# A change to a kernel

A Trainium2 kernel in raw Bass. Each change is traced through the code before it is run; then its result is given, and at the end why.

## The inputs

From the reference program:

~~~python
D_MODEL = 1024
BATCH = 1
SEQ = 512
DEPTH = 1
GRID_W = 64
CTX_LEN = 256
N_Q_HEADS = 8
N_KV_HEADS = 2
HEAD_DIM = 64
GROUP = N_Q_HEADS // N_KV_HEADS
ATTN_DIM = N_Q_HEADS * HEAD_DIM
KV_DIM = N_KV_HEADS * HEAD_DIM
CONV_DIM = D_MODEL - ATTN_DIM
MIX_DIM = ATTN_DIM + CONV_DIM
CONV_K = 3
OFF_K = ATTN_DIM
OFF_V = OFF_K + KV_DIM
OFF_B = OFF_V + KV_DIM
OFF_C = OFF_B + CONV_DIM
OFF_U = OFF_C + CONV_DIM
MIX_IN_DIM = OFF_U + CONV_DIM
D_FF = 2816
N_MOD = 9
ROPE_THETA = 10000.0
Q_BLOCK = 128
ATTN_SCALE = HEAD_DIM ** -0.5
EPS = 1e-6
CHUNK = 64
N_META = 16
DN_HEADS = 8
DN_DK = 128
DN_DV = 256
DN_CONV = 4
DN_QK = DN_HEADS * DN_DK
DN_V = DN_HEADS * DN_DV
SB_HEADS = 8
SB_DH = 128
SB_W = SB_HEADS * SB_DH
SB_BLOCK = 128
D_FF_2 = -(-8 * D_MODEL // (3 * 256)) * 256
PROJ_WIDTH = 2 * DN_QK + 2 * DN_V + 2 * DN_HEADS + 3 * SB_W + 2 * D_MODEL
RMS_EPS = 1e-6
L2_EPS = 1e-6
_drawn_inputs = setup_inputs
def setup_inputs(seed=0):
    out = dict(first_inputs(seed))
    for name, value in second_inputs(seed + 1).items():
        if name != "x":
            out[name + "_2"] = value
    return out
def setup_inputs(seed=0):
    import zlib
    import numpy as np
    out = dict(_drawn_inputs(seed))
    spreads = {}
    factors = {'norm_ffn1': 5.793,
     'q_norm': 8.0,
     'k_norm': 8.0,
     'attn_out_norm': 4.316,
     'conv_out_norm': 4.358,
     'norm_ffn2': 6.478,
     'norm_mix_gain_2': 4.062,
     'dn_out_norm_gain_2': 8.0,
     'sb_q_norm_gain_2': 27.492,
     'sb_k_norm_gain_2': 26.957,
     'norm_ffn_gain_2': 12.953}
    for name, (base, spread) in spreads.items():
        noise = np.random.default_rng([zlib.crc32(name.encode()), seed]).standard_normal(out[name].shape)
        drawn = base * np.exp(spread * noise) if base else spread * noise
        out[name] = __import__('jax').numpy.asarray(drawn.astype(out[name].dtype))
    for name, factor in factors.items():
        out[name] = (out[name] * factor).astype(out[name].dtype)
    return out
~~~

## The kernel

This version passes the check below. Parts that the changes do not touch are left out, as marked.

~~~python
from contextlib import ExitStack
import concourse.bass as bass
from concourse import mybir
BASE = 16512
TOP = 229344
P = 128
F32 = mybir.dt.float32
F32R = mybir.dt.float32r
ALU = mybir.AluOpType
ACT = mybir.ActivationFunctionType
AX = mybir.AxisListType
D = 1024
KT = 8
TX = 512
TC = 256
T1 = TX + TC
T2 = 528
NH = 8
FF = 22
# ... lines 20 to 44 left out
SIZES = [P] * 4 + [16]
# ... lines 46 to 71 left out
def delta_order():
    first = products("w_proj", [1 + j for j in range(4)] + [7 + j for j in range(4)] + [5, 6])
# ... lines 74 to 160 left out
DELTA = delta_order()
# ... lines 162 to 170 stand in the diff
    def ada(j):
        plan.extend(("w_ada", 8 * j + i, 8, False) for i in range(8))
# ... lines 173 to 205 left out
    for n, (name, i, nt, parts) in enumerate(plan):
# ... lines 207 to 217 left out
PLAN = unit_plan()
RAW, PARTS = 3, 4
UNIT = {u[:2]: n for n, u in enumerate(PLAN)}
SPLITS = [n for n, u in enumerate(PLAN) if u[3]]
SPLIT = {n: m for m, n in enumerate(SPLITS)}
ADA = {n: a for a, n in enumerate(n for n, u in enumerate(PLAN) if not u[3] and u[1] // 8 not in (2, 3, 4))}
# ... lines 224 to 229 stand in the diff
           (split_of("w_proj", 1), split_of("w_o2", 0))]
LOW = ["pool" if any(a <= m < b for a, b in _POOLED) else "dve" for m in range(len(SPLITS))]
# ... lines 232 to 234 left out
        self.order, self.last, self.held, self.of = list(banks), {}, {}, {}
    def use(self, name, sem, value, keep=False):
        bank = self.order.pop(0)
        self.of[name] = (bank, self.last.get(bank))
        self.last[bank] = (sem, value)
        if keep:
            self.held[name] = bank
        else:
            self.order.append(bank)
# ... lines 244 to 247 left out
class Line:
# ... lines 249 to 252 left out
        self.before = None
        self.table = None
    def wait_ge(self, sem, value):
        if value > self.met.get(sem.name, 0):
            self.met[sem.name] = value
            self.e.wait_ge(sem, value)
    def own(self):
        if self.before is not None:
            self.wait_ge(*self.before)
    def then_inc(self, instruction, sem):
        instruction.then_inc(sem, 1)
        self.sent[sem.name] = self.sent.get(sem.name, 0) + 1
        self.before = (sem, self.sent[sem.name])
# ... lines 266 to 273 left out
    def copy(self, out, in_, sem):
        self.act(out, in_, ACT.Copy, sem)
    def tt(self, out, a, b, op, sem):
        self.own()
        self.then_inc(self.e.tensor_tensor(out, a, b, op), sem)
    def ts(self, out, a, s1, s2, op0, op1, sem):
        self.own()
        if s2 is None:
            self.then_inc(self.e.tensor_scalar(out, a, s1, None, op0), sem)
        else:
            self.then_inc(self.e.tensor_scalar(out, a, s1, s2, op0, op1), sem)
    def stt(self, out, a, s, b, op0, op1, sem):
        self.own()
        self.then_inc(self.e.scalar_tensor_tensor(out=out, in0=a, scalar=s, in1=b, op0=op0, op1=op1), sem)
# ... lines 288 to 290 left out
class Signals:
# ... lines 292 to 310 stand in the diff
        self.q_raw, self.q_sq, self.q_mm, self.q_ln, self.q_v, self.q_exp = (
            new("q_raw"), new("q_sq"), new("q_mm"), new("q_ln"), new("q_v"), new("q_exp"))
# ... lines 313 to 317 left out
        self.conv_in, self.conv_u, self.conv = new("conv_in"), new("conv_u"), new("conv")
        self.dg_dve, self.dg_act, self.gate_turn, self.gate_col = (
# ... lines 320 to 327 stand in the diff
            new("p_pair"), new("p_u"), new("p_turn"), new("p_ut"), new("p_level"))
        self.p_x, self.p_xc, self.p_um, self.p_us = new("p_x"), new("p_xc"), new("p_um"), new("p_us")
        self.p_vt, self.p_vs, self.p_qg, self.p_kg = new("p_vt"), new("p_vs"), new("p_qg"), new("p_kg")
        self.s_k, self.s_r, self.s_v, self.s_vc, self.s_d, self.s_o, self.s_s, self.s_oc = (
            new("s_k"), new("s_r"), new("s_v"), new("s_vc"), new("s_d"), new("s_o"), new("s_s"), new("s_oc"))
        self.n_sq, self.n_mm, self.n_ln, self.n_v, self.n_exp, self.n_step, self.n_z, self.n_hi, self.n_lo = (
# ... lines 334 to 342 stand in the diff
        self.pv, self.oc, self.oc_hi, self.oc_lo, self.sb_branch = (
            new("pv"), new("oc"), new("oc_hi"), new("oc_lo"), new("sb_branch"))
        self.sig, self.gated = new("sig"), new("gated")
        self.mix_add, self.final, self.o2_add = new("mix_add"), new("final"), new("o2_add")
class Mem:
    def __init__(self, nc, at):
        self.nc, self.at = nc, at
    def put(self, name, shape, dt=F32):
        n = 4
        for d in shape[1:]:
            n *= d
        t = self.nc.alloc_sbuf_tensor_at(name, shape, dt, offset=self.at)
        self.at += (n + 31) // 32 * 32
        assert self.at <= TOP, (name, self.at - TOP)
        return t
class Tiles:
    def __init__(self, nc):
        mem = Mem(nc, BASE)
        self.small = mem.put("small", [P, NSMALL])
        self.const = mem.put("const", [P, NCONST])
        self.raw = [mem.put(f"w_raw{i}", [P, 8, P]) for i in range(RAW)]
        self.hi = [mem.put(f"w_hi{i}", [P, 8, P], F32R) for i in range(PARTS)]
        self.lo = [mem.put(f"w_lo{i}", [P, 8, P], F32R) for i in range(PARTS)]
        self.M = mem.put("M", [P, 9, KT, 2])
        self.AM = mem.put("AM", [P, 3, KT, 2])
        self.GM = mem.put("GM", [P, 2, KT, 2])
# ... lines 369 to 371 left out
        high = low + 2 * 4 * TX * 4 + 512
        mem = Mem(nc, high)
        self.xh = mem.put("x1h", [P, KT, T1], F32R)
        self.xl = mem.put("x1l", [P, KT, T1], F32R)
        after_xn = mem.at
        self.X = mem.put("X", [P, KT, T1])
# ... lines 378 to 383 stand in the diff
        self.row = mem.put("row", [2, 2, 512])
        t = Mem(nc, low)
# ... lines 386 to 388 left out
        self.const1 = mem.put("const1", [P, NCONST1])
# ... lines 390 to 432 left out
        self.S = mem.put("S", [P, 2 * P])
# ... lines 434 to 441 left out
        mem.at = self.fs_at
# ... lines 443 to 456 left out
    def c1(self, name):
        a, n = CONST1[name]
# ... lines 459 to 464 stand in the diff
US = [0, 3, 6, 9, 11, 13, 14]
XC = [0, 2, 4, 6, 7, 8, 9]
# ... lines 467 to 473 stand in the diff
RAW_AT = {u: n + 1 for n, u in enumerate(ev[2] for ev in DELTA + STICK
# ... lines 475 to 479 left out
class Banks:
    def __init__(self, s):
# ... lines 482 to 489 stand in the diff
        r.use(("ada", 5, 1), s.ada_row, 12)
        r.use(("adaturn", 5), s.ada_m, 6)
# ... lines 492 to 556 left out
    def ada(self, r, s, j):
        r.use(("ada", j, 0), s.ada_row, 2 * j + 1)
        r.use(("ada", j, 1), s.ada_row, 2 * j + 2)
        r.use(("adaturn", j), s.ada_m, j + 1)
# ... lines 561 to 674 left out
def tensor(e, s, t, B, ps):
    w = Line(e)
    cs = t.cs
    def bank_of(name):
        bank, before = B.of[name]
        if before is not None:
            w.wait_ge(*before)
# ... lines 682 to 684 left out
    def quantum(name, i, k, xh, xl, cols, ready=None, first=0):
        m = split_of(name, i)
        nt = PLAN[SPLITS[m]][2]
        hi, lo = t.hi[m % PARTS], t.lo[m % PARTS]
        if k == 0:
            w.wait_ge(s.high, m + 1)
            low_of(m)
        out = pair(ps, bank_of(("p", m)))
        kk = (k + first) % nt
        if ready is not None:
            w.wait_ge(ready[0], ready[2] + kk + 1)
            w.wait_ge(ready[1], ready[2] + kk + 1)
        for j, (c0, n) in enumerate(cols):
            for p, (a, x) in enumerate(((hi, xh), (hi, xl), (lo, xh))):
                ins = e.matmul(out[:, 512 * j:512 * j + n], a[:, kk, :], x[:, kk, c0:c0 + n],
                               start=k == 0 and p == 0, stop=k == nt - 1 and p == 2)
        if k == nt - 1:
            w.then_inc(ins, s.product)
    def product(name, i, xh, xl, cols, ready=None, first=0):
        for k in range(PLAN[UNIT[name, i]][2]):
            quantum(name, i, k, xh, xl, cols, ready, first)
    def ada_units(j, u):
        bank = pair(ps, bank_of(("ada", j, u)))
# ... lines 708 to 715 stand in the diff
            w.then_inc(ins, s.ada)
    def ada_sum(j, u):
# ... lines 718 to 721 left out
            ins = e.matmul(bank[0:2, 0:512], t.pick[:, 2 * v:2 * v + 2], t.ada_acc[:, u, v, :], start=v == 0, stop=v == 1)
# ... lines 723 to 728 stand in the diff
                              cs("ident", 2, 2))
        w.then_inc(ins, s.ada_turn)
    def ada(j):
        ada_units(j, 0)
        ada_units(j, 1)
        ada_turn(j)
# ... lines 735 to 741 stand in the diff
    def total_direct(occ, sq, tiles, cols):
# ... lines 743 to 749 left out
    def ffn(n, xh, xl, hh, hl, cols, occ):
# ... lines 751 to 759 stand in the diff
                    ada_turn(ADA_TURNS[f])
                if n == 1 and f == 0:
                    ada_turn(8)
# ... lines 763 to 770 stand in the diff
    ada_units(5, 1)
    ada_turn(5)
    ada_units(6, 0)
    ada_units(6, 1)
    for ev in QKV:
# ... lines 776 to 781 left out
        elif ev[0] == "ones":
            i = ev[1]
            out = pair(ps, bank_of(ev))
            w.wait_ge(s.const1, 16)
# ... lines 786 to 804 left out
    for ev in ATTENTION:
# ... lines 806 to 834 left out
        elif ev[0] == "mm":
            m = split_of("w_mix_in", ev[2])
            if ev[3] == 0:
                w.wait_ge(s.high, m + 1)
# ... lines 839 to 841 left out
            hi, lo = t.hi[m % PARTS], t.lo[m % PARTS]
            for p, (a, x) in enumerate(((hi, t.xh), (hi, t.xl), (lo, t.xh))):
                ins = e.matmul(out, a[:, k, :], x[:, k, 0:TX], start=k == 0 and p == 0, stop=k == KT - 1 and p == 2)
            if k == KT - 1:
                w.then_inc(ins, s.product)
# ... lines 847 to 853 left out
    for k in range(KT):
        m = split_of("w_mix_out", k)
        if k == 0:
            w.wait_ge(s.high, m + 1)
            low_of(m)
            for kk in (4, 5, 6, 7, 0, 1, 2, 3):
                at = 16 + (kk - 4 if kk >= 4 else kk + 4) + 1
                w.wait_ge(s.mod_hi, at)
                w.wait_ge(s.mod_lo, at)
                out = pair(ps, bank_of(("p", m)))
                hi, lo = t.hi[m % PARTS], t.lo[m % PARTS]
# ... lines 865 to 888 left out
        for i, (r, (c0, n)) in enumerate(((0, COLS2[0]), (0, COLS2[1]), (32, COLS2[0]), (32, COLS2[1]))):
# ... lines 890 to 896 left out
        for c0, n, C in WIDE:
# ... lines 898 to 904 left out
    def turn(h):
        UT = t.UT[h % 2]
        for i, (c0, n, C) in enumerate(WIDE):
# ... lines 908 to 914 left out
        for i, (c0, n, C) in enumerate(WIDE[:XC[lv] - XC[lv - 1]]):
# ... lines 916 to 928 left out
        c0, n, C = WIDE[0 if i in (0, 1, 3) else 1]
# ... lines 930 to 937 left out
        for i, (c0, n, C) in enumerate(WIDE[:XC[lv] - XC[lv - 1]]):
# ... lines 939 to 991 left out
        for i, (c0, n) in enumerate(COLS2):
# ... lines 993 to 996 left out
    def l2(h, i, ev):
        w.wait_ge(s.l2_sq, 2 * h + i + 1)
        for j, (c0, n) in enumerate(COLS2):
            bank = ps[:, bank_of((*ev, j)), :]
            w.then_inc(e.matmul(bank[:, 0:n], cs("ones"), t.r[0][:, c0:c0 + n], start=True, stop=True), s.l2_mm)
    def branch(h, k):
# ... lines 1003 to 1009 left out
        hi, lo = t.hi[m % PARTS], t.lo[m % PARTS]
        for j, (c0, n) in enumerate(COLS2):
# ... lines 1012 to 1050 left out
    def head_norm(h, i, ev):
        w.wait_ge(s.k_sq, 2 * h + i + 1)
        for j, (c0, n) in enumerate(COLS2):
            bank = ps[:, bank_of((*ev, j)), :]
            w.then_inc(e.matmul(bank[:, 0:n], cs("ones"), t.sr[2][:, c0:c0 + n], start=True, stop=True), s.k_mm)
    def scores(h, jb):
        n = SIZES[jb]
        w.wait_ge(s.k_norm, 3 * h + 3)
        for i, (c0, wd) in enumerate(SPANS[jb]):
# ... lines 1060 to 1062 left out
    def stick_values(h):
        w.wait_ge(s.k_raw, RAW_AT[49 + 3 * h + 2])
        for i, (c0, n, C) in enumerate(WIDE):
# ... lines 1066 to 1074 left out
        for i, (c0, wd) in enumerate(SPANS[jb]):
# ... lines 1076 to 1086 left out
        for i, (c0, wd) in enumerate(COLS2):
# ... lines 1088 to 1094 left out
    def stick_branch(h, k):
        m = split_of("w_bsb", h)
        if k == 0:
            w.wait_ge(s.high, m + 1)
# ... lines 1099 to 1102 left out
        hi, lo = t.hi[m % PARTS], t.lo[m % PARTS]
        for j, (c0, n) in enumerate(COLS2):
            for p, (a, b) in enumerate(((hi, t.sbh), (hi, t.sbl), (lo, t.sbh))):
                ins = e.matmul(out[:, 512 * j:512 * j + n], a[:, k, :], b[:, 0, c0:c0 + n], start=p == 0, stop=p == 2)
        w.then_inc(ins, s.product)
# ... lines 1108 to 1131 left out
def scalar(e, s, t, B, ps, ins, x_spill, h_spill):
# ... lines 1133 to 1135 left out
    def highs(m, last):
        while split[0] <= min(m + PARTS, last):
            n = split[0]
# ... lines 1139 to 1148 stand in the diff
        else:
            w.wait_ge(s.ada, ADA[UNIT["w_ada", 8 * j + 4 * u + 3]] + 1)
        w.wait_ge(s.ada_turn, j)
        w.copy(t.row[:, u, :], pair(ps, B.of["ada", j, u][0])[0:2, 0:512], s.ada_row)
    def ada_rows(j):
        ada_row(j, 0)
# ... lines 1155 to 1161 stand in the diff
            w.wait_ge(s.dmm, DMM[occ] + k - 1)
# ... lines 1163 to 1171 left out
        w.act(y, tt, ACT.Exp, s.root_exp, scale=-0.5)
    def mod_hi(occ, k, hi, z):
        w.wait_ge(s.mod_ab, MOD_AT[occ] + MOD_PER[occ] * (k + 1))
        w.copy(hi[:, k, :], z[k % 4], s.mod_hi)
    def ffn(n, hh, sl, hf, cols, src, occ, acc, sq, last):
        for p, (f0, nf) in enumerate(FF_PARTS):
            def hidden(f):
                w.wait_ge(s.ff_mul, FF * n + f + 1)
                w.copy(hh[:, f - f0, :], hf[f % 2], s.ff_hi)
            for f in range(f0, f0 + nf):
# ... lines 1182 to 1187 left out
                w.wait_ge(s.product, DONE[m])
                w.wait_ge(s.ff_mul, max(FF * n + f - 1, 0))
                w.act(as_halves(sl[f % 2], cols), halves(pair(ps, B.of["p", m][0]), cols), ACT.Silu, s.ff_silu)
                highs(m, last)
            for k in range(KT):
# ... lines 1193 to 1196 left out
                if p == 2 and occ is not None and k > 0:
                    w.wait_ge(s.ff_add, added(n, p, k - 1))
                    square(occ, k - 1, src[:, k - 1, :], acc, sq)
        if occ is not None:
# ... lines 1201 to 1222 stand in the diff
    e.dma_start(x_spill, t.X[:, :, 0:TX]).then_inc(s.x_out, 16)
    ada_row(5, 0)
# ... lines 1225 to 1232 left out
    w.wait_ge(s.product, end_of("w_out1_2", KT - 1))
    w.wait_ge(s.x_out, 16)
    w.wait_ge(s.mod_ab, 32)
    e.dma_start(t.const1[:], ins["const1"]).then_inc(s.const1, 16)
    last = split_of("w_mix_in", 18)
    for ev in QKV + [("mm", None, 7, 0)]:
        if ev[0] == "mm" and ev[3] == 0:
            i = ev[2]
            if 0 < i < 7:
# ... lines 1242 to 1245 left out
                w.wait_ge(s.product, DONE[m])
# ... lines 1247 to 1252 left out
        elif ev[0] == "ones":
            i = ev[1]
            T = TX if i < 4 else T1
# ... lines 1256 to 1259 left out
        elif ev[0] == "vturn":
            m = split_of("w_mix_in", 6)
            w.wait_ge(s.product, DONE[m])
# ... lines 1263 to 1279 left out
    def conv_in(j):
        i, which = divmod(j, 3)
        m = split_of("w_mix_in", 7 + j)
        w.wait_ge(s.product, DONE[m])
# ... lines 1284 to 1303 left out
    w.wait_ge(s.product, end_of("w_mix_in", 18))
# ... lines 1305 to 1313 left out
    for occ, src in ((2, t.mixc), (3, t.att)):
# ... lines 1315 to 1321 left out
    last = split_of("w_mix_out", KT - 1)
# ... lines 1323 to 1339 left out
    last = split_of("w_out2_2", KT - 1)
# ... lines 1341 to 1351 left out
    last = split_of("w_proj", 88)
# ... lines 1353 to 1388 left out
        for c0, n, C in WIDE:
            w.act(t.DT[0:n, c0:c0 + C, 0:n], t.DT[0:n, c0:c0 + C, 0:n], ACT.Exp, s.p_exp)
        for c0, n, C in WIDE:
            w.act(t.ekd[0:n, c0:c0 + C], t.ekd[0:n, c0:c0 + C], ACT.Exp, s.p_exp)
        w.act(t.gB[:], t.gB[:], ACT.Exp, s.p_exp)
    def turn(h):
        for i, (c0, n, C) in enumerate(WIDE):
# ... lines 1396 to 1398 left out
        for i, (c0, n, C) in enumerate(WIDE[:XC[lv] - XC[lv - 1]]):
# ... lines 1400 to 1420 left out
        for i, (c0, n) in enumerate(COLS2):
# ... lines 1422 to 1441 left out
    def l2(h, i, ev):
        w.wait_ge(s.l2, 2 * h + i)
        for j, (c0, n) in enumerate(COLS2):
# ... lines 1445 to 1463 left out
        if ended is not None and ev[0] in ("mm", "branch", "silu"):
# ... lines 1465 to 1506 left out
    w.wait_ge(s.product, PRODUCT["w_bdn", 2 * NH - 1, 3])
    w.wait_ge(s.n_lo, 2 * NH)
    w.wait_ge(s.branch, KT * NH)
    def square_head(h, i):
        w.wait_ge(s.k_mm, 4 * h + 2 * i)
        w.act(t.sr[2][:], t.Fs[h % 2][:, i, :], ACT.Square, s.k_sq)
    def head_norm(h, i, ev):
        w.wait_ge(s.k_norm, 3 * h + 2 * i)
        for j, (c0, n) in enumerate(COLS2):
            w.wait_ge(s.k_mm, 4 * h + 2 * i + j + 1)
# ... lines 1517 to 1521 left out
        for i, (c0, wd) in enumerate(SPANS[jb]):
# ... lines 1523 to 1531 left out
        for i, (c0, n, C) in enumerate(WIDE):
# ... lines 1533 to 1539 left out
    def weighed(h):
        for i, (c0, n) in enumerate(COLS2):
# ... lines 1542 to 1544 left out
        if h > 0:
            w.wait_ge(s.product, PRODUCT["w_bsb", h - 1, KT - 1])
# ... lines 1547 to 1549 left out
        if ended is not None and ev[0] in ("mm", "branch", "qsq", "ksq"):
# ... lines 1551 to 1580 left out
    last = len(SPLITS) - 1
    w.wait_ge(s.product, end_of("w_proj", 88))
# ... lines 1583 to 1593 left out
def vector(e, s, t, B, ps):
    w = Line(e)
    sm, cs = t.sm, t.cs
    split = [0, 0]
# ... lines 1598 to 1607 stand in the diff
                acc = t.ada_acc[:, u, c, :]
                if k == 0:
# ... lines 1610 to 1612 left out
    def lows(m, last):
        while split[0] <= min(m + PARTS, last):
            n = split[0]
            split[0] += 1
            for at in range(split[1], SPLITS[n]):
                if at in ADA_V:
                    ada_weigh(*divmod(PLAN[at][1], 8))
            split[1] = SPLITS[n]
# ... lines 1621 to 1627 stand in the diff
        ap = pair(ps, B.of["adaturn", j][0])
        w.wait_ge(s.ada_turn, j + 1)
# ... lines 1630 to 1636 stand in the diff
    def root(occ, v, tt, y):
# ... lines 1638 to 1641 left out
    def mod_lo(occ, k, lo, hi, z):
        w.wait_ge(s.mod_hi, KT * occ + k + 1)
        w.tt(lo[:, k, :], z, hi[:, k, :].bitcast(F32), ALU.subtract, s.mod_lo)
    def modulate(occ, x, y, groups, i, j, hi, lo, z, beside=None):
        for k in range(KT):
            zk = z[k % 4]
            if k >= 4:
                w.wait_ge(s.mod_hi, KT * occ + k - 3)
# ... lines 1650 to 1656 stand in the diff
            if k:
                mod_lo(occ, k - 1, lo, hi, z[(k - 1) % 4])
            if beside is not None and k == 6:
                beside()
        mod_lo(occ, KT - 1, lo, hi, z[(KT - 1) % 4])
    def gained(occ, x, y, gain, hi, lo, z):
        for k in range(KT):
            if k >= 4:
                w.wait_ge(s.mod_hi, KT * occ + k - 3)
# ... lines 1666 to 1669 left out
    def ffn(n, x, hh, hl, sl, hf, cols, groups, gate, last):
        def gated_product(f, m):
            w.wait_ge(s.product, DONE[m])
            w.wait_ge(s.ff_silu, FF * n + f + 1)
            if f >= 2:
                w.wait_ge(s.ff_hi, FF * n + f - 1)
            w.tt(as_halves(hf[f % 2], cols), as_halves(sl[f % 2], cols), halves(pair(ps, B.of["p", m][0]), cols),
                 ALU.mult, s.ff_mul)
        def hidden(f, f0):
            w.wait_ge(s.ff_hi, FF * n + f + 1)
            w.tt(hl[:, f - f0, :], hf[f % 2], hh[:, f - f0, :].bitcast(F32), ALU.subtract, s.ff_lo)
        def add(k, m):
            w.wait_ge(s.product, DONE[m])
# ... lines 1683 to 1690 left out
        for p, (f0, nf) in enumerate(FF_PARTS):
            for f in range(f0, f0 + nf):
# ... lines 1693 to 1700 left out
                if n == 0:
                    if f - 1 in ADA_TURNS:
# ... lines 1703 to 1712 stand in the diff
                    gated_product(f0 + nf - 1, m - 1)
# ... lines 1714 to 1720 left out
        add(KT - 1, split_of(f"w_out{n + 1}_2", KT - 1))
# ... lines 1722 to 1734 stand in the diff
    root_v(1, D, f[2], COLS1)
# ... lines 1736 to 1739 left out
    w.wait_ge(s.product, end_of("w_out1_2", KT - 1))
    w.wait_ge(s.mod_hi, 2 * KT)
    ada(6)
    w.wait_ge(s.const1, 16)
    for ev in QKV:
        if ev[0] == "ones":
            i = ev[1]
            T = TX if i < 4 else T1
            raw, v, tt, y = (a[:, 0:T] for a in t.qk[i % 2][0:4])
# ... lines 1749 to 1755 left out
        elif ev[0] == "rot":
            i = ev[1]
            raw, v, tt, y = (a[:] for a in t.qk[i % 2][0:4])
# ... lines 1759 to 1774 left out
    def largest(n):
# ... lines 1776 to 1778 left out
        w.then_inc(e.reduce_max(x[:, 0:1], pair(ps, B.of["score", n][0])[:, 0:T1], AX.X), s.softmax)
# ... lines 1780 to 1786 left out
    def convolved(i):
        m = split_of("w_mix_in", 9 + 3 * i)
        w.wait_ge(s.product, DONE[m])
# ... lines 1790 to 1811 left out
    w.wait_ge(s.product, end_of("w_mix_in", 18))
# ... lines 1813 to 1819 left out
    last = split_of("w_mix_out", KT - 1)
# ... lines 1821 to 1853 left out
    last = split_of("w_out2_2", KT - 1)
# ... lines 1855 to 1863 left out
    last = split_of("w_proj", 88)
# ... lines 1865 to 1891 left out
        for c0, n, C in WIDE:
# ... lines 1893 to 1909 left out
        for c0, n, C in WIDE:
# ... lines 1911 to 1917 left out
        for c0, n, C in WIDE:
# ... lines 1919 to 1923 left out
        for i, (c0, n, C) in enumerate(WIDE):
# ... lines 1925 to 1936 left out
        c0, n, C = WIDE[0 if i in (0, 1, 3) else 1]
# ... lines 1938 to 1948 left out
        for i, (c0, n, C) in enumerate(WIDE[:XC[lv] - XC[lv - 1]]):
# ... lines 1950 to 1977 left out
        for i, (c0, n) in enumerate(COLS2):
# ... lines 1979 to 1990 left out
    def l2(h, i, ev):
        y = t.r[5][:]
        for j, (c0, n) in enumerate(COLS2):
# ... lines 1994 to 2002 stand in the diff
        u = split_of("w_bdn", 2 * h + k // 4)
        w.wait_ge(s.product, PRODUCT["w_bdn", 2 * h + k // 4, k % 4])
# ... lines 2005 to 2011 left out
    w.wait_ge(s.mod_hi, 5 * KT)
# ... lines 2013 to 2057 left out
    def head_norm(h, i, ev):
        v, tt, y = t.sr[5][:], t.sr[0][:], t.sr[1][:]
        for j, (c0, n) in enumerate(COLS2):
# ... lines 2061 to 2069 stand in the diff
            w.ts(dst, dst, float(P) ** -0.5, None, ALU.mult, None, s.k_norm)
    def softplus(h, jb):
        n, lo = SIZES[jb], jb * P
# ... lines 2073 to 2077 left out
    def less(h, jb):
        n, lo = SIZES[jb], jb * P
        for i, (c0, wd) in enumerate(SPANS[jb]):
# ... lines 2081 to 2085 left out
    def strict(h, jb):
        n, lo = SIZES[jb], jb * P
# ... lines 2088 to 2090 left out
    def stick_branch(h, k):
        w.wait_ge(s.product, PRODUCT["w_bsb", h, k])
# ... lines 2093 to 2132 left out
    w.wait_ge(s.product, end_of("w_proj", 88))
    last = len(SPLITS) - 1
# ... lines 2135 to 2137 left out
    for k in range(KT):
        m = split_of("w_o2", k)
        lows(m - 1, last)
        w.wait_ge(s.product, DONE[m])
# ... lines 2142 to 2147 left out
def gpsimd(e, s, t, B):
# ... lines 2149 to 2151 left out
    def lows(m, last):
        while split[0] <= min(m + PARTS, last):
            n = split[0]
# ... lines 2155 to 2161 stand in the diff
            w.wait_ge(s.square, KT * SQUARES[occ] + k + 1)
            w.tt(acc, acc, sq[k % 2], ALU.add, s.square_sum)
    def modulate(occ, root, x, y, z):
        w.wait_ge(s.root, 3 * (root + 1))
        for k in (2, 5):
            if k >= 4:
                w.wait_ge(s.mod_hi, KT * occ + k - 3)
                w.wait_ge(s.mod_lo, KT * occ + k - 3)
            w.tt(z[k % 4], x[:, k, :], y, ALU.mult, s.mod_pool)
    w.memset(t.pick[:], 0.0, s.pick)
# ... lines 2172 to 2179 stand in the diff
    w.wait_ge(s.x_out, 16)
    w.wait_ge(s.mod_lo, 2 * KT)
    w.wait_ge(s.mod_hi, 2 * KT)
    w.memset(t.cu[:], 0.0, s.zeros)
    w.memset(t.vp[:], 0.0, s.zeros)
    last = split_of("w_mix_in", 18)
    w.wait_ge(s.const1, 16)
# ... lines 2187 to 2201 left out
    w.wait_ge(s.mod_lo, 5 * KT)
    w.wait_ge(s.mod_hi, 5 * KT)
    w.memset(t.craw[:], 0.0, s.zeros)
    w.memset(t.gbt[:], 0.0, s.zeros)
    last = split_of("w_proj", 88)
    lows(split_of("w_proj", 0), last)
    def decay(h):
        for i, (c0, n, C) in enumerate(WIDE):
# ... lines 2210 to 2213 left out
        for i, (c0, n, C) in enumerate(WIDE[:XC[lv] - XC[lv - 1]]):
# ... lines 2215 to 2223 left out
        if ended is not None and ev[0] in ("mm", "branch", "silu"):
# ... lines 2225 to 2254 left out
        if ended is not None and ev[0] in ("mm", "branch"):
# ... lines 2256 to 2261 left out
    sums(7, t.f2[5][:], [t.f2[2][:], t.f2[3][:]])
# ... lines 2263 to 2269 stand in the diff
                w.wait_ge(s.low_pool if LOW[m] == "pool" else s.low_dve, LOW_COUNT[m])
            elif before in ADA:
# ... lines 2272 to 2278 stand in the diff
def program(nc, ins, out):
# ... lines 2280 to 2298 left out
    def put(name, a, at=0):
        c[:, CONST[name][0] + at:CONST[name][0] + at + a.shape[1]] = a
# ... lines 2301 to 2338 left out
    def put(name, v, rows=P):
        s, n = SMALL[name]
        sm[0:rows, s:s + n] = v
# ... lines 2342 to 2395 left out
    ins = {n: nc.dram_tensor("in_" + n, v.shape, F32, kind="ExternalInput").ap() for n, v in a.items()}
# ... lines 2397 to 2401 left out
~~~

## The check

Each version is built for the chip and then run in the instruction-level simulator with its race detector on. The run must end, and the outputs must be finite and agree with the reference within bounds. A version can fail by a data race, a semaphore race, a deadlock, NaN or inf, wrong values, a read of memory that it has not written, or a refusal by the build. The simulator fills memory that was never written with NaN and refuses most reads of bytes that still belong to an earlier tile.

## Change 1, to the kernel above

~~~diff
--- before.py
+++ after.py
@@ -162,9 +162,9 @@
 STICK = stick_order()
 QKV = qkv_order()
 ATTENTION = attention_order()
-ADA_UNITS = {f: [(2, 2 * f), (2, 2 * f + 1)] for f in range(4)}
+ADA_UNITS = {1: [(2, 0), (2, 1), (2, 2)], 2: [(2, 3), (2, 4), (2, 5)], 3: [(2, 6), (2, 7)]}
 ADA_UNITS.update({f: [(3 + (f - 4) // 8, (f - 4) % 8)] for f in range(4, 20)})
-ADA_SUMS = {2: (2, 0), 4: (2, 1), 8: (3, 0), 12: (3, 1), 16: (4, 0), 20: (4, 1)}
+ADA_SUMS = {3: (2, 0), 4: (2, 1), 8: (3, 0), 12: (3, 1), 16: (4, 0), 20: (4, 1)}
 ADA_TURNS = {5: 2, 13: 3, 21: 4}
 def unit_plan():
     plan = []
@@ -224,6 +224,10 @@
 ADA_V = {n: a for a, n in enumerate(n for n, u in enumerate(PLAN) if not u[3] and u[1] // 8 in (2, 3, 4))}
 PRODUCT = {u: n + 1 for n, u in enumerate(finish_order(PLAN))}
 DONE = [PRODUCT[(*PLAN[n][:2], {"w_bdn": 3, "w_bsb": 7}.get(PLAN[n][0], 0))] for n in SPLITS]
+EARLY = {n: divmod(n - RAW, 3) for n in range(RAW, RAW + 12)}
+def ring(n):
+    r = n if n < RAW else n - len(EARLY)
+    return r % RAW, r // RAW + 1
 def split_of(name, i):
     return SPLIT[UNIT[name, i]]
 _POOLED = [(split_of("w_mix_in", 0), split_of("w_mix_out", 0)),
@@ -292,19 +296,22 @@
     def __init__(self, nc, ctx):
         def new(name):
             return ctx.enter_context(nc.semaphore(name))
-        self.small, self.const, self.x, self.const1 = new("small"), new("const"), new("x"), new("const1")
+        self.small, self.const, self.const1 = new("small"), new("const"), new("const1")
+        self.x = [new("x_first"), new("x_second")]
         self.x_out, self.x_back, self.meta = new("x_out"), new("x_back"), new("meta")
         self.h_out, self.h_back, self.out = new("h_out"), new("h_back"), new("out")
         self.raw = [new(f"raw{i}") for i in range(RAW)]
+        self.early = [new(f"early{i}") for i in range(len(EARLY) // 3)]
         self.high, self.low_dve, self.low_pool = new("high"), new("low_dve"), new("low_pool")
         self.product, self.ada = new("product"), new("ada")
         self.ada_v, self.ada_sum, self.pick = new("ada_v"), new("ada_sum"), new("pick")
         self.silu_c, self.ada_row, self.ada_turn, self.ada_m = new("silu_c"), new("ada_row"), new("ada_turn"), new("ada_m")
-        self.gains = new("gains")
+        self.step = new("step")
         self.square, self.square_sum, self.sum_mm = new("square"), new("square_sum"), new("sum_mm")
+        self.first_sum = new("first_sum")
         self.dsq, self.dmm = new("dsq"), new("dmm")
         self.root_ln, self.root_v, self.root_exp, self.root = new("root_ln"), new("root_v"), new("root_exp"), new("root")
-        self.mod_dve, self.mod_pool, self.mod_ab = new("mod_dve"), new("mod_pool"), new("mod_ab")
+        self.mod_pool, self.mod_ab = new("mod_pool"), new("mod_ab")
         self.mod_hi, self.mod_lo = new("mod_hi"), new("mod_lo")
         self.ff_silu, self.ff_mul, self.ff_hi, self.ff_lo, self.ff_add = (
             new("ff_silu"), new("ff_mul"), new("ff_hi"), new("ff_lo"), new("ff_add"))
@@ -320,8 +327,8 @@
             new("dg_dve"), new("dg_act"), new("gate_turn"), new("gate_col"))
         self.d_raw, self.d_tap, self.d_silu, self.z_raw, self.z_silu = (
             new("d_raw"), new("d_tap"), new("d_silu"), new("z_raw"), new("z_silu"))
-        self.l2_sq, self.l2_mm, self.l2_ln, self.l2_v, self.l2_exp, self.l2_step, self.l2 = (
-            new("l2_sq"), new("l2_mm"), new("l2_ln"), new("l2_v"), new("l2_exp"), new("l2_step"), new("l2"))
+        self.l2_sq, self.l2_mm, self.l2_ln, self.l2_v, self.l2_exp, self.l2 = (
+            new("l2_sq"), new("l2_mm"), new("l2_ln"), new("l2_v"), new("l2_exp"), new("l2"))
         self.p_bc, self.p_gb, self.p_dt, self.p_exp, self.p_incl, self.p_gl, self.p_lt = (
             new("p_bc"), new("p_gb"), new("p_dt"), new("p_exp"), new("p_incl"), new("p_gl"), new("p_lt"))
         self.p_pair, self.p_u, self.p_turn, self.p_ut, self.p_level = (
@@ -334,9 +341,8 @@
             new("n_sq"), new("n_mm"), new("n_ln"), new("n_v"), new("n_exp"), new("n_step"), new("n_z"),
             new("n_hi"), new("n_lo"))
         self.branch = new("branch")
-        self.k_raw, self.k_sq, self.k_mm, self.k_ln, self.k_v, self.k_exp, self.k_step, self.k_norm = (
-            new("k_raw"), new("k_sq"), new("k_mm"), new("k_ln"), new("k_v"), new("k_exp"), new("k_step"),
-            new("k_norm"))
+        self.k_raw, self.k_sq, self.k_mm, self.k_ln, self.k_v, self.k_exp, self.k_norm = (
+            new("k_raw"), new("k_sq"), new("k_mm"), new("k_ln"), new("k_v"), new("k_exp"), new("k_norm"))
         self.z_mm, self.z_copy, self.z_abs, self.z_ln, self.z_sp, self.vt_mm, self.vt = (
             new("z_mm"), new("z_copy"), new("z_abs"), new("z_ln"), new("z_sp"), new("vt_mm"), new("vt"))
         self.w_mm, self.w_sub, self.w_exp, self.w_out = new("w_mm"), new("w_sub"), new("w_exp"), new("w_out")
@@ -378,6 +384,8 @@
         self.h1h = mem.put("h1h", [P, 8, T1], F32R)
         self.h1l = mem.put("h1l", [P, 8, T1], F32R)
         t = Mem(nc, low)
+        self.early = Mem(nc, after_xn + 4 * KT * T1).put("w_early", [P, len(EARLY), 2, 512])
+        self.z1 = Mem(nc, after_xn - 4 * KT * T1).put("z1", [P, KT, T1])
         self.f1 = [(t if i < 5 else mem).put(f"f1_t{i}", [P, T1]) for i in range(6)]
         self.ada_acc = mem.put("ada_acc", [P, 2, 2, 512])
         mem.at = max(mem.at, TOP - 4224)
@@ -459,6 +467,8 @@
         return self.const1[:, a:a + n]
 ADD_AT, ADD_PER = [0, 48, 72], [2, 1, 1]
 SQUARES = {0: 0, 1: 1, 4: 2, 5: 3, 7: 4}
+def summed(occ, s, n):
+    return (s.first_sum, n) if occ == 0 else (s.square_sum, 7 * (SQUARES[occ] - 1) + n)
 DIRECT = {2: 0, 3: 4, 6: 8}
 MOD_AT, MOD_PER = {0: 0, 1: 16, 2: 32, 3: 40, 4: 48, 6: 56}, {0: 2, 1: 2, 2: 1, 3: 1, 4: 1, 6: 1}
 DMM = {2: 0, 3: 3, 6: 6}
@@ -467,7 +477,7 @@
 SPANS = [[(0, 264), (264, 264)]] + [[(jb * P, T2 - jb * P)] for jb in range(1, 5)]
 SPAN_AT = [0, 2, 3, 4, 5, 6]
 W_AT = {4: 0, 3: 1, 2: 2, 1: 3, 0: 4}
-POOLED = {0: 0, 1: 2, 3: 4}
+POOLED = {1: 0, 3: 2}
 SUB_AT = {4: 0, 3: 2, 2: 4, 1: 6, 0: 8}
 def added(n, p, k):
     return ADD_AT[n] + ADD_PER[n] * (KT * p + k + 1)
@@ -482,8 +492,10 @@
         self.of = {}
         r = Ring([0, 1, 2, 3])
         self.ada(r, s, 0)
+        r.use(("ada", 1, 0), s.ada_row, 3)
         r.use(("sum", 0), s.root_v, 1)
-        self.ada(r, s, 1)
+        r.use(("ada", 1, 1), s.ada_row, 4)
+        r.use(("adaturn", 1), s.ada_m, 2)
         self.ffn(r, s, 0)
         r.use(("ada", 5, 0), s.ada_row, 11)
         r.use(("sum", 1), s.root_v, 2)
@@ -708,8 +720,13 @@
         w.wait_ge(s.silu_c, 1)
         for v in range(4):
             n = UNIT["w_ada", 8 * j + 4 * u + v]
-            w.wait_ge(s.raw[n % RAW], 16 * (n // RAW + 1))
-            a = t.raw[n % RAW][:].rearrange("p a b -> p (a b)").rearrange("p (a b) -> p a b", a=2)
+            if n in EARLY:
+                w.wait_ge(s.early[EARLY[n][0]], 16)
+                a = t.early[:, n - RAW, :, :]
+            else:
+                slot, turn = ring(n)
+                w.wait_ge(s.raw[slot], 16 * turn)
+                a = t.raw[slot][:].rearrange("p a b -> p (a b)").rearrange("p (a b) -> p a b", a=2)
             for i in range(2):
                 k = 2 * v + i
                 ins = e.matmul(bank[0:2, 0:512], t.sc[:, 2 * k:2 * k + 2], a[:, i, :], start=k == 0, stop=k == KT - 1)
@@ -723,6 +740,7 @@
         w.then_inc(ins, s.ada_sum)
     def ada_turn(j):
         bank = pair(ps, bank_of(("adaturn", j)))
+        w.wait_ge(s.const, 16)
         w.wait_ge(s.ada_row, 2 * j + 2)
         for i in range(8):
             ins = e.transpose(bank[:, 2 * i:2 * i + 2], t.row[:, i // 4, (i % 4) * P:(i % 4 + 1) * P],
@@ -735,7 +753,7 @@
     def total(occ, acc, cols):
         out = pair(ps, bank_of(("sum", occ)))
         w.wait_ge(s.const, 16)
-        w.wait_ge(s.square_sum, 7 * SQUARES[occ] + 7)
+        w.wait_ge(*summed(occ, s, 7))
         for j, (c0, n) in enumerate(cols):
             ins = e.matmul(out[:, 512 * j:512 * j + n], cs("ones"), acc[:, c0:c0 + n], start=True, stop=True)
         w.then_inc(ins, s.sum_mm)
@@ -751,9 +769,13 @@
         name = f"w_in{n + 1}"
         for p, (f0, nf) in enumerate(FF_PARTS):
             for f in range(f0, f0 + nf):
-                ready = (s.mod_hi, s.mod_lo, KT * occ) if f == 0 else None
-                product(name, f, xh, xl, cols, ready)
-                product(name, FF + f, xh, xl, cols)
+                if f == 0:
+                    for k in range(KT):
+                        quantum(name, f, k, xh, xl, cols, (s.mod_hi, s.mod_lo, KT * occ))
+                        quantum(name, FF + f, k, xh, xl, cols)
+                else:
+                    product(name, f, xh, xl, cols)
+                    product(name, FF + f, xh, xl, cols)
                 if n == 0 and f in ADA_SUMS:
                     ada_sum(*ADA_SUMS[f])
                 if n == 0 and f in ADA_TURNS:
@@ -763,8 +785,10 @@
             for k in range(KT):
                 product(f"w_out{n + 1}_{p}", k, hh, hl, cols, (s.ff_hi, s.ff_lo, FF * n + f0) if k == 0 else None)
     ada(0)
+    ada_units(1, 0)
     total(0, t.f1[5], COLS1)
-    ada(1)
+    ada_units(1, 1)
+    ada_turn(1)
     ffn(0, t.xh, t.xl, t.h1h, t.h1l, COLS1, 0)
     ada_units(5, 0)
     total(1, t.f1[5], COLS1)
@@ -1139,10 +1163,11 @@
             split[0] += 1
             at = SPLITS[n]
             nt = PLAN[at][2]
-            w.wait_ge(s.raw[at % RAW], 16 * (at // RAW + 1))
+            slot, filled = ring(at)
+            w.wait_ge(s.raw[slot], 16 * filled)
             if n >= PARTS:
                 w.wait_ge(s.product, DONE[n - PARTS])
-            w.copy(t.hi[n % PARTS][:, 0:nt, :], t.raw[at % RAW][:, 0:nt, :], s.high)
+            w.copy(t.hi[n % PARTS][:, 0:nt, :], t.raw[slot][:, 0:nt, :], s.high)
     def ada_row(j, u):
         if j in (2, 3, 4):
             w.wait_ge(s.ada_sum, 2 * (j - 2) + u + 1)
@@ -1155,7 +1180,7 @@
         ada_row(j, 1)
     def square(occ, k, src, acc, sq):
         if k >= 3:
-            w.wait_ge(s.square_sum, 7 * SQUARES[occ] + k - 2)
+            w.wait_ge(*summed(occ, s, k - 2))
         w.act(acc if k == 0 else sq[k % 2], src, ACT.Square, s.square)
     def square_direct(occ, k, src, sq):
         if k >= 2:
@@ -1201,22 +1226,26 @@
             w.wait_ge(s.ff_add, added(n, 2, KT - 1))
             square(occ, KT - 1, src[:, KT - 1, :], acc, sq)
     e.dma_start(t.small[:], ins["small"]).then_inc(s.small, 16)
+    for i in range(2):
+        e.dma_start(t.X[:, 4 * i:4 * i + 4, :].rearrange("p a b -> p (a b)"),
+                    ins["x"][:, 4 * T1 * i:4 * T1 * (i + 1)]).then_inc(s.x[i], 16)
     e.dma_start(t.const[:], ins["const"]).then_inc(s.const, 16)
-    e.dma_start(t.X[:].rearrange("p a b -> p (a b)"), ins["x"]).then_inc(s.x, 16)
     w.wait_ge(s.small, 16)
     w.act(t.sc[:], sm("c", 0, 16), ACT.Silu, s.silu_c)
-    w.wait_ge(s.x, 16)
     for k in range(KT):
+        w.wait_ge(s.x[k // 4], 16)
         square(0, k, t.X[:, k, :], t.f1[5][:], [t.f1[0][:], t.f1[1][:]])
     ada_rows(0)
     w.wait_ge(s.const, 16)
     root_ln(0, D, t.f1[3][:], COLS1)
     root_exp(t.f1[4][:], t.f1[3][:])
-    ada_rows(1)
+    ada_row(1, 0)
+    last = split_of("w_out1_2", KT - 1)
+    highs(split_of("w_in1", FF) - PARTS, last)
+    ada_row(1, 1)
     z1 = [a[:] for a in t.f1[0:4]]
     for k in range(KT):
         mod_hi(0, k, t.xh, z1)
-    last = split_of("w_out1_2", KT - 1)
     highs(split_of("w_in1", 0) - 1, last)
     ffn(0, t.h1h, [a[:] for a in t.f1[0:2]], [a[:] for a in t.f1[2:4]], COLS1, t.X, 1, t.f1[5][:],
         [t.f1[0][:], t.f1[1][:]], last)
@@ -1598,10 +1627,11 @@
     def ada_weigh(j, v):
         n = UNIT["w_ada", 8 * j + v]
         u = v // 4
-        w.wait_ge(s.raw[n % RAW], 16 * (n // RAW + 1))
+        slot, filled = ring(n)
+        w.wait_ge(s.raw[slot], 16 * filled)
         w.wait_ge(s.ada_sum, max(2 * (j - 3) + u + 1, 0))
         w.wait_ge(s.silu_c, 1)
-        a = t.raw[n % RAW][:].rearrange("p a b -> p (a b)").rearrange("p (a b) -> p a b", a=2)
+        a = t.raw[slot][:].rearrange("p a b -> p (a b)").rearrange("p (a b) -> p a b", a=2)
         for i in range(2):
             k = 2 * (v % 4) + i
             for c in range(2):
@@ -1621,7 +1651,7 @@
             if LOW[n] == "dve":
                 nt = PLAN[SPLITS[n]][2]
                 w.wait_ge(s.high, n + 1)
-                w.tt(t.lo[n % PARTS][:, 0:nt, :], t.raw[SPLITS[n] % RAW][:, 0:nt, :],
+                w.tt(t.lo[n % PARTS][:, 0:nt, :], t.raw[ring(SPLITS[n])[0]][:, 0:nt, :],
                      t.hi[n % PARTS][:, 0:nt, :].bitcast(F32), ALU.subtract, s.low_dve)
     def ada(j):
         bias = sm("b_ada", 8 * j, 8).unsqueeze(2).broadcast_to([P, 8, 2])
@@ -1630,7 +1660,7 @@
         w.tt(t.M[:, j, :, :], ap[:, 0:16].rearrange("p (a b) -> p a b", b=2), bias, ALU.add, s.ada_m)
     def scales(i, j, gain):
         g = sm(gain, 0, 8).unsqueeze(2).broadcast_to([P, KT, 2])
-        w.stt(t.AM[:, i, :, :], t.M[:, j, :, :], 1.0, g, ALU.add, ALU.mult, s.gains)
+        w.stt(t.AM[:, i, :, :], t.M[:, j, :, :], 1.0, g, ALU.add, ALU.mult, s.step)
     def root_v(occ, dim, v, cols):
         w.wait_ge(s.root_ln, occ + 1)
         w.ts(as_halves(v, cols), halves(pair(ps, B.of["sum", occ][0]), cols), 1.0 / dim, EPS, ALU.mult, ALU.add, s.root_v)
@@ -1650,7 +1680,7 @@
             if k % 3 == 2:
                 w.wait_ge(s.mod_pool, POOLED[occ] + k // 3 + 1)
             else:
-                w.tt(zk, x[:, k, :], y, ALU.mult, s.mod_dve)
+                w.tt(zk, x[:, k, :], y, ALU.mult, s.step)
             for g, (c0, n) in enumerate(groups):
                 w.ts(zk[:, c0:c0 + n], zk[:, c0:c0 + n], t.AM[:, i, k, g:g + 1], t.M[:, j, k, g:g + 1], ALU.mult,
                      ALU.add, s.mod_ab)
@@ -1703,10 +1733,10 @@
                         ada(ADA_TURNS[f - 1])
                 elif n == 1 and f == 1:
                     ada(8)
-                    w.ts(t.GM[:, 1, :, :], t.M[:, 8, :, :], 0.5, None, ALU.mult, None, s.gains)
+                    w.ts(t.GM[:, 1, :, :], t.M[:, 8, :, :], 0.5, None, ALU.mult, None, s.step)
                 lows(m, last)
             if n == 0 and p == 0:
-                w.ts(t.GM[:, 0, :, :], t.M[:, 2, :, :], 0.5, None, ALU.mult, None, s.gains)
+                w.ts(t.GM[:, 0, :, :], t.M[:, 2, :, :], 0.5, None, ALU.mult, None, s.step)
             for k in range(KT):
                 m = split_of(f"w_out{n + 1}_{p}", k)
                 if k == 0:
@@ -1722,13 +1752,26 @@
     G1 = [(0, TX), (TX, TC)]
     f = [a[:] for a in t.f1]
     w.wait_ge(s.small, 16)
+    for k in range(1, KT):
+        w.wait_ge(s.square, k + 1)
+        w.tt(f[5], f[5], f[k % 2], ALU.add, s.first_sum)
     ada(0)
     root_v(0, D, f[2], COLS1)
     root(0, f[2], f[3], f[4])
+    for k in range(KT):
+        w.tt(t.z1[:, k, :], t.X[:, k, :], f[4], ALU.mult, s.step)
+    last = split_of("w_out1_2", KT - 1)
+    lows(split_of("w_in1", FF) - PARTS, last)
     ada(1)
     scales(0, 1, "norm_ffn1")
-    modulate(0, t.X, f[4], G1, 0, 0, t.xh, t.xl, f[0:4])
-    last = split_of("w_out1_2", KT - 1)
+    for k in range(KT):
+        w.wait_ge(s.mod_hi, max(k - 3, 0))
+        for g, (c0, n) in enumerate(G1):
+            w.ts(f[k % 4][:, c0:c0 + n], t.z1[:, k, c0:c0 + n], t.AM[:, 0, k, g:g + 1], t.M[:, 0, k, g:g + 1], ALU.mult,
+                 ALU.add, s.mod_ab)
+        if k:
+            mod_lo(0, k - 1, t.xl, t.xh, f[(k - 1) % 4])
+    mod_lo(0, KT - 1, t.xl, t.xh, f[(KT - 1) % 4])
     lows(split_of("w_in1", 0) - 1, last)
     ffn(0, t.X, t.h1h, t.h1l, f[0:2], f[2:4], COLS1, G1, t.GM[:, 0], last)
     scales(1, 4, "norm_mix")
@@ -1994,9 +2037,9 @@
             w.wait_ge(s.l2_ln, 4 * h + 2 * i + j + 1)
             w.ts(t.r[1][:, c0:c0 + n], ps[:, B.of[(*ev, j)][0], 0:n], 1.0, EPS, ALU.mult, ALU.add, s.l2_v)
         w.wait_ge(s.l2_exp, 2 * h + i + 1)
-        w.stt(t.r[2][:], y, -0.5, t.r[1][:], ALU.mult, ALU.mult, s.l2_step)
-        w.tt(t.r[2][:], t.r[2][:], y, ALU.mult, s.l2_step)
-        w.stt(y, t.r[2][:], 1.5, y, ALU.add, ALU.mult, s.l2_step)
+        w.stt(t.r[2][:], y, -0.5, t.r[1][:], ALU.mult, ALU.mult, s.step)
+        w.tt(t.r[2][:], t.r[2][:], y, ALU.mult, s.step)
+        w.stt(y, t.r[2][:], 1.5, y, ALU.add, ALU.mult, s.step)
         dst = t.QK[h % 3][:, i, :]
         w.stt(dst, dst, float(P) ** -0.5 if i == 0 else 1.0, y, ALU.mult, ALU.mult, s.l2)
     def branch(h, k):
@@ -2061,9 +2104,9 @@
             w.wait_ge(s.k_ln, 4 * h + 2 * i + j + 1)
             w.ts(v[:, c0:c0 + n], ps[:, B.of[(*ev, j)][0], 0:n], 1.0 / P, EPS, ALU.mult, ALU.add, s.k_v)
         w.wait_ge(s.k_exp, 2 * h + i + 1)
-        w.stt(tt, y, -0.5, v, ALU.mult, ALU.mult, s.k_step)
-        w.tt(tt, tt, y, ALU.mult, s.k_step)
-        w.stt(y, tt, 1.5, y, ALU.add, ALU.mult, s.k_step)
+        w.stt(tt, y, -0.5, v, ALU.mult, ALU.mult, s.step)
+        w.tt(tt, tt, y, ALU.mult, s.step)
+        w.stt(y, tt, 1.5, y, ALU.add, ALU.mult, s.step)
         dst = t.Fs[h % 2][:, i, :]
         w.stt(dst, dst, sm("sbq" if i == 0 else "sbk"), y, ALU.mult, ALU.mult, s.k_norm)
         if i == 0:
@@ -2155,7 +2198,7 @@
             split[0] += 1
             if LOW[n] == "pool":
                 w.wait_ge(s.high, n + 1)
-                w.tt(t.lo[n % PARTS][:], t.raw[SPLITS[n] % RAW][:], t.hi[n % PARTS][:].bitcast(F32), ALU.subtract,
+                w.tt(t.lo[n % PARTS][:], t.raw[ring(SPLITS[n])[0]][:], t.hi[n % PARTS][:].bitcast(F32), ALU.subtract,
                      s.low_pool)
     def sums(occ, acc, sq):
         for k in range(1, KT):
@@ -2172,8 +2215,6 @@
     w.memset(t.pick[:, 0:1], 1.0, s.pick)
     w.memset(t.pick[:, 3:4], 1.0, s.pick)
     f = [a[:] for a in t.f1]
-    sums(0, f[5], f[0:2])
-    modulate(0, 0, t.X, f[4], f[0:4])
     sums(1, f[5], f[0:2])
     modulate(1, 1, t.X, f[4], f[0:4])
     w.wait_ge(s.product, end_of("w_out1_2", KT - 1))
@@ -2263,7 +2304,13 @@
 def sync(e, s, t, ins, out):
     w = Line(e)
     for n, (name, i, nt, parts) in enumerate(PLAN):
-        before = n - RAW
+        if n in EARLY:
+            g, first = EARLY[n]
+            if first == 0:
+                e.dma_start(t.early[:, 3 * g:3 * g + 3, :, :].rearrange("p a b c -> p a (b c)"),
+                            ins[name][i:i + 3].rearrange("a p b -> p a b")).then_inc(s.early[g], 16)
+            continue
+        before = n - RAW if n >= 2 * RAW + len(EARLY) else n - RAW - len(EARLY)
         if before >= 0:
             if PLAN[before][3]:
                 m = SPLIT[before]
@@ -2272,7 +2319,8 @@
                 w.wait_ge(s.ada, ADA[before] + 1)
             else:
                 w.wait_ge(s.ada_v, 4 * (ADA_V[before] + 1))
-        e.dma_start(t.raw[n % RAW][:, 0:nt, :].rearrange("p a b -> p (a b)"), ins[name][i]).then_inc(s.raw[n % RAW], 16)
+        slot = ring(n)[0]
+        e.dma_start(t.raw[slot][:, 0:nt, :].rearrange("p a b -> p (a b)"), ins[name][i]).then_inc(s.raw[slot], 16)
     w.wait_ge(s.ff_add, added(2, 2, KT - 1))
     e.dma_start(out, t.H[:, :, 16:T2]).then_inc(s.out, 16)
     w.wait_ge(s.out, 16)
~~~

### Trace

1. The diff, hunk by hunk.
- `ADA_UNITS`, `ADA_SUMS`: no ada unit at f=0; 3, 3 and 2 units at f=1, 2, 3; sum (2,0) moves to f=3.
- `EARLY`, `ring`: units 3..14 leave the raw ring.
- `Signals`: x becomes two semaphores; four `early`, `first_sum` and `step` are added; `gains`, `mod_dve`, `l2_step`, `k_step` go.
- `Tiles`: `early` and `z1` are laid over existing bytes.
- `summed`, `POOLED`: counts are rebased.
- `Banks`: ("sum",0) sits between ("ada",1,0) and ("ada",1,1).
- Tensor: early operands, a const wait, interleaved f=0 products, total between the two halves of ada 1.
- Scalar: split x load, highs between `ada_row(1,0)` and `ada_row(1,1)`.
- Vector: occurrence-0 sums and whole modulation, with `step` elsewhere.
- Gpsimd: occurrence 0 removed. Sync: grouped early loads.

2. Ring arithmetic. `ring(n)` gives n=0,1,2 slots 0,1,2, turn 1. For n=15, r=3: slot 0, turn 2. n=16 has slot 1, n=17 slot 2, both turn 2; n=18 has r=6, slot 0, turn 3. Sync uses `before = n - RAW if n >= 2 * RAW + len(EARLY)`, threshold 18. So 15, 16, 17 wait on units 0, 1, 2 (`s.ada` 1, 2, 3), and 18 waits on unit 15, `ADA` value 16. Slots agree with predecessors. The scalar, vector and pool readers use `ring` too.

3. Early loads. Four groups start at n=3,6,9,12 and read `ins[name][i:i+3]`. The ada calls for j=0 and 1 appear to occupy plan entries 0..15; the passing bank order and the constant 12 fit this, though the plan lines are partly left out. Source [3,128,1024] becomes p a b; destination is [128,3,1024]. Tensor waits 16 on its group's own semaphore, the full DMA count that the Trainium skill's DMA page requires, and reads `t.early[:, n - RAW]`, indices 0..11.

4. Does `early` overrun? It starts at `after_xn` + 24576, directly after X. Size is 12·2·512·4 = 49152 bytes. `h1h` plus `h1l` is 2·8·768·4 = 49152. It ends exactly where `f1[5]` begins. The first h1h write waits `ff_mul`, which follows `product`, incremented by matmuls behind all ada 1 matmuls. The skill's TensorE page says matmuls complete in program order, so the alias is closed.

5. `z1` starts at `after_xn` − 24576, exactly `xl`. Could `mod_lo` destroy a z1 row still needed? At k=1, the ts reads `z1[:,1]` first, then `mod_lo(0, 0)` writes `xl[:,0]`, whose z1 row was consumed at k=0. At k=7 the last lo write follows the last reads. `own()` waits between each pair. Tensor reads xl only after `mod_lo`.

6. First sum. Scalar square k=0 writes f[5], k=1 f[1], k=2 f[0], and k=3 rewrites f[1] after `first_sum` 1. Vector k=1 waits square 2, adds f[1] and increments to 1. At k=7 scalar waits `first_sum` 5, the reader of f[1] at k=5; vector then reaches 7. Total waits 7. Occurrence 1 on pool starts `square_sum` at zero, and `summed` gives 7·0+n. Occurrence 4 gives 7+n. Counts are consistent.

7. X arrives in halves: rows 0..3 on x[0], 4..7 on x[1], and scalar waits by `k // 4`. Vector reads X only after square 8, so both halves have been observed.

8. Modulation. Vector issues 16 `mod_ab`, matching `MOD_AT[1]` = 16. At k=4, f[0] is rewritten after mod_hi 1, which read k=0; the subtract that read it was vector's own. At k<4: f[0] and f[1] were written by squares already waited; f[2] and f[3] were used by the root, with f[4] used for z1 afterwards on the same engine. Root's internal waits are left out, but its interface is unchanged. Pool's missing occurrence 0 removes two `mod_pool`, and `POOLED` moves 2→0 and 4→2.

9. Banks. Pairs: (0,0)→0, (0,1)→1, turn 0→2, (1,0)→3, sum 0→0 after ada_row 1, (1,1)→1 after ada_row 2, turn 1→2 after ada_m 1. Tensor issues in this order. Then p0 takes 3 after ada_row 3, and p1 takes 0 after root_v 1. Vector's root_v itself waits for scalar's ln, so it covers both readers.

10. Is there a cycle at start? Scalar: squares, rows 0, ln, exp, row (1,0), highs(−3), row (1,1). `highs(1 - 4)` covers splits 0 and 1. These are units 16 and 17 if f=0 has no ada, loaded once ada reaches 2 and 3, long met. Vector: sums, ada 0, root, z1, lows for 0 and 1 needing high 2, ada 1 needing turn 2. Turn 2 needs rows 3 and 4, and row 4 comes after the highs. Tensor (1,1) needs unit 15, which needs ada 1. No edge points backwards. `highs(-1)` then continues with 2 and 3; weighs of ada 2 happen in vector's lows after modulation, and nothing there waits for a later scalar step. The unseen placement of ada units within f does not alter this.

11. Interleaved f=0: at k=0 the second product needs high and low for m+1. The helpers run PARTS=4 ahead, and modulation does not wait on products, so vector reaches its lows. The two accumulations use different bank pairs, so the zero-region rule on the Trainium skill's PSUM page is kept. First finishes at k=7 before the second, preserving product counts. Later ffns use the same finish order.

12. Sum (2,0) at f=3 needs units (2,0..3), placed by f=2. After f=2's products vector's lows reach split 9, so those are weighed. Sum (2,1) at f=4 needs (2,7) from f=3, also covered. Turn 2 stays at f=5.

13. `step` is incremented only by vector, and `own()` waits the cumulative count. Semaphores grow by 7−4 = 3; the total cannot be formed from these lines. Removed names might occur in omitted lines, which nothing printed suggests.

14. `ada_turn` gains a const wait, needed since const now loads after x; total and scalar root_ln keep theirs.

15. Weighing: no failure was followed to its end. The riskiest new access is `z1` over `xl`, closed by the ts-before-`mod_lo` order with `own()`; next is `early` over h1h/h1l, closed by product completion. The forecast is a pass, with residual doubt in the omitted lines and the semaphore total.

Verdict before the run: it passes the check (chance of passing: 86 in 100).

### Result

The version passed the check. It also gave the right result on a Trainium2 chip.

## Why change 1 passed

A near version failed with a data race:

~~~text
RaceCondition: Single-core race (core 0)
READ(const_50) without proper synchronization with prior op WRITE(const_50) that updates const to 16, but this READ only waited on const >= 0. The prior op is SDMA packets on HWDGE queue of Activation (qActDynamicHW) engines 0,1,2,3,4,5,6,7,8,9,10,11,12,13,14,15 (#3 on engine 0).
Prior Instruction I-1015 : ACT DMACopy out=[dt.float32@const_50_set:[[1537, 128], [1, 1537]]] in=[dt.float32@in_const_set:[[1537, 128], [1, 1537]]] queue=qActDynamicHW mode=Copy oob_is_err=True cce_op=AluOpType.bypass single_packet=False ant_dge_precooked=True  update:S[const]+=16
[cut]
~~~

From that version to this one:

~~~diff
--- before.py
+++ after.py
@@ -309,4 +309,5 @@
         self.step = new("step")
         self.square, self.square_sum, self.sum_mm = new("square"), new("square_sum"), new("sum_mm")
+        self.first_sum = new("first_sum")
         self.dsq, self.dmm = new("dsq"), new("dmm")
         self.root_ln, self.root_v, self.root_exp, self.root = new("root_ln"), new("root_v"), new("root_exp"), new("root")
@@ -467,4 +468,6 @@
 ADD_AT, ADD_PER = [0, 48, 72], [2, 1, 1]
 SQUARES = {0: 0, 1: 1, 4: 2, 5: 3, 7: 4}
+def summed(occ, s, n):
+    return (s.first_sum, n) if occ == 0 else (s.square_sum, 7 * (SQUARES[occ] - 1) + n)
 DIRECT = {2: 0, 3: 4, 6: 8}
 MOD_AT, MOD_PER = {0: 0, 1: 16, 2: 32, 3: 40, 4: 48, 6: 56}, {0: 2, 1: 2, 2: 1, 3: 1, 4: 1, 6: 1}
@@ -738,4 +741,5 @@
     def ada_turn(j):
         bank = pair(ps, bank_of(("adaturn", j)))
+        w.wait_ge(s.const, 16)
         w.wait_ge(s.ada_row, 2 * j + 2)
         for i in range(8):
@@ -750,5 +754,5 @@
         out = pair(ps, bank_of(("sum", occ)))
         w.wait_ge(s.const, 16)
-        w.wait_ge(s.square_sum, 7 * SQUARES[occ] + 7)
+        w.wait_ge(*summed(occ, s, 7))
         for j, (c0, n) in enumerate(cols):
             ins = e.matmul(out[:, 512 * j:512 * j + n], cs("ones"), acc[:, c0:c0 + n], start=True, stop=True)
@@ -1177,5 +1181,5 @@
     def square(occ, k, src, acc, sq):
         if k >= 3:
-            w.wait_ge(s.square_sum, 7 * SQUARES[occ] + k - 2)
+            w.wait_ge(*summed(occ, s, k - 2))
         w.act(acc if k == 0 else sq[k % 2], src, ACT.Square, s.square)
     def square_direct(occ, k, src, sq):
@@ -1751,5 +1755,5 @@
     for k in range(1, KT):
         w.wait_ge(s.square, k + 1)
-        w.tt(f[5], f[5], f[k % 2], ALU.add, s.square_sum)
+        w.tt(f[5], f[5], f[k % 2], ALU.add, s.first_sum)
     ada(0)
     root_v(0, D, f[2], COLS1)
~~~

The easiest place to break was the identity read in `ada_turn`, which takes `cs("ident", 2, 2)` from the const tile. In the passing kernel `ada_turn` had no const wait. There the const load was issued before the x load on the Activation queue, and scalar waited `s.x` before `ada_rows(0)`. Tensor then waited `ada_row`. The Trainium skill's DMA page says an engine's increment lands only after its earlier writes. Both loads span 128 partitions, so k = 16, and a full x count implied that const had landed.

The change issues const after both x halves, so neither `s.x` count covers it. Scalar's own `w.wait_ge(s.const, 16)` follows `ada_rows(0)`, and tensor's wait in `total` follows `ada(0)`. The new `w.wait_ge(s.const, 16)` in `ada_turn` restores the order.

The near version lacks that line. Its message reports a READ of const that waited only on `const >= 0`, against I-1015, the load that updates const to 16. The reader is not named in the part shown. The only const wait that the second diff adds is the one in `ada_turn`, and `ada_turn(0)` is the first const read on tensor in the printed lines. The other lines of that diff move the occurrence-0 sums from `square_sum` to `first_sum` and touch no access to const, so they do not bear on this message. The rule, from the message and the skill page: a DMA's bytes may be read only behind its full count, or behind something that implies it.

The trace in hindsight. The forecast was right. Step 14 closed the decisive place: "`ada_turn` gains a const wait, needed since const now loads after x". Step 15 instead ranked `z1` over `xl` as the riskiest access, while the near version's run failed at const. Recounted without a difference: ring slots (step 2), 49152 bytes (step 4), sum counts (step 6), bank order (step 9), 7−4 = 3 (step 13). Steps 3, 8, 12 and 13 rested partly on left-out lines: plan order, root's waits, placement of weighing, removed names and the semaphore total. The passing run settles those doubts for this version, and the chip result was right too.

To carry over. When a load moves behind another on its DMA queue, find every reader of its tile that had relied on the other load's semaphore, and check that each now waits, before its first read, for the moved load's full count or for something that implies it.
